# A change to a kernel

A Trainium2 kernel in Tile. Each change is traced through the code before it is run; then its result is given, and at the end why.

## The inputs

From the reference program:

~~~python
D_MODEL = 2048
BATCH = 1
SEQ = 256
DEPTH = 1
GRID_W = 64
CTX_LEN = 256
MLA_HEADS = 8
Q_LORA = 512
KV_LORA = 256
NOPE_DIM = 128
ROPE_DIM = 64
V_DIM = 128
QK_DIM = NOPE_DIM + ROPE_DIM
ROPE_THETA = 10000.0
Q_BLOCK = 128
CHUNK = 128
SGU_GROUPS = 8
SGU_WIDTH = 1024
SGU_GROUP_DIM = SGU_WIDTH // SGU_GROUPS
D_FF = ((8 * D_MODEL // 3 + 255) // 256) * 256
N_BRANCH = 2
N_MOD = 6
EPS = 1e-6
OFF_KVC = Q_LORA
OFF_U = OFF_KVC + KV_LORA + ROPE_DIM
OFF_V = OFF_U + SGU_WIDTH
OFF_GATE = OFF_V + SGU_WIDTH
IN_COLS = OFF_GATE + N_BRANCH * D_MODEL
kernel_name = "hybrid_mla_sgu_prefix_dit_block"
_first_inputs = setup_inputs
_narrow_inputs = setup_inputs
~~~

The reference program's inputs, by name, type and shape:

~~~text
x: float32 [1, 256, 2048]
c: float32 [1, 2048]
ctx: float32 [1, 256, 2048]
c_ctx: float32 [2048]
w_mod: float32 [1, 2048, 12288]
b_mod: float32 [1, 12288]
norm1_g: float32 [1, 2048]
w_in: float32 [1, 2048, 6976]
q_norm_g: float32 [1, 512]
kv_norm_g: float32 [1, 256]
w_uq: float32 [1, 512, 1536]
w_ukv: float32 [1, 256, 2048]
qk_norm_q: float32 [1, 192]
qk_norm_k: float32 [1, 192]
sgu_norm_g: float32 [1, 1024]
sgu_norm_b: float32 [1, 1024]
w_spatial: float32 [1, 8, 128, 128]
b_spatial: float32 [1, 8, 128]
w_br_attn: float32 [1, 1024, 2048]
w_br_sgu: float32 [1, 1024, 2048]
w_out: float32 [1, 2048, 2048]
norm2_g: float32 [1, 2048]
w_ffn_in: float32 [1, 2048, 11264]
w_ffn_out: float32 [1, 5632, 2048]
~~~

## The kernel

This version passes the check below. Parts that the changes do not touch are left out, as marked.

~~~python
from contextlib import ExitStack
import numpy as np
import concourse.bass as bass
import concourse.tile as tile
from concourse import mybir
from concourse._compat import with_exitstack
F32 = mybir.dt.float32
F32R = mybir.dt.float32r
AF = mybir.ActivationFunctionType
ALU = mybir.AluOpType
P = 128
D = 2048
KT = D // P
SEQ = 256
CTX = 256
TOK = SEQ + CTX
GRID_W = 64
HEADS = 8
Q_LORA = 512
KV_LORA = 256
NOPE = 128
ROPE = 64
V_DIM = 128
QK_DIM = NOPE + ROPE
CHUNK = 128
GROUPS = 8
SGU_W = 1024
D_FF = 5632
FT = D_FF // P
EPS = 1e-6
OFF_KVC = Q_LORA
OFF_U = OFF_KVC + KV_LORA + ROPE
OFF_V = OFF_U + SGU_W
OFF_GATE = OFF_V + SGU_W
WCOLS = 2048
WHALF = 1024
WPART = 512
RAW_BUFS = 10
MOD2_NOW = ((2, 1), (3, 0), (3, 1))
MOD2_DUE = 7
PM_BUFS = 4
W_BUFS = 8
GATE_RATE = 2.2
ATT_RATE = 2.9
SGU_RATE = 0.0
MOD_RATE = 1.4
KGROUPS = [list(range(a, b)) for a, b in ((0, 2), (2, 4), (4, 6), (6, 8), (8, 12), (12, 16))]
KV_ENDS = [6, 8, 12, 16]
MOD1 = [[0], [1], [2, 3], [4, 5], [6, 7], [8, 9], [10, 11], [12, 13], [14, 15]]
ORDER = "MMCMCCCMCCCCCXMKCMCKCMCKMCCCMCCKCCACCCC"
X2_AT = 8
HOLD_AT = 0
NT_KV, NT_Q, NT_V, NT_U, NT_G = 3, 4, 8, 8, 32
NT_GE = 4
NT_IN = NT_Q + NT_V + NT_U + NT_GE
ATT_GATES = [2, 2, 2, 2, 0, 4, 0, 2]
UQ_GATES = [2, 2, 0, 0, 0, 0]
SGU_GATES = [4, 4]
RW_BMOD, RW_N2, RW_SG, RW_SB, RW_BSP = 0, 16, 20, 22, 24
PR_BMOD = 0
PR_N1 = 96
PR_N2 = PR_N1 + KT
PR_QN = PR_N2 + KT
PR_KVN = PR_QN + 4
PR_GQ = PR_KVN + 2
PR_GK = PR_GQ + 2
PR_END = PR_GK + 2
C_HALF = 2 * P + 2 * SEQ
C_ROW = C_HALF + 2
C_SEL = C_ROW + 4
C_QUAD = C_SEL + 2
CST_END = C_QUAD + P
def in_chunks():
    out = []
    for g, ks in enumerate(KGROUPS):
        c = max(1, (WCOLS // P) // len(ks))
        out += [(g, list(range(i, min(i + c, NT_IN)))) for i in range(0, NT_IN, c)]
    return out
def kv_groups():
    return [list(range(a, b)) for a, b in zip([0] + KV_ENDS, KV_ENDS)]
@with_exitstack
def block_kernel(
    ctx: ExitStack,
# ... lines 84 to 91 left out
    win: bass.AP,
    wkv: bass.AP,
    wgate: bass.AP,
    wuq: bass.AP,
# ... lines 96 to 106 left out
):
    nc = tc.nc
    V = nc.vector
    S = nc.scalar
    cp = ctx.enter_context(tc.tile_pool(name="cp", bufs=1))
    wp = ctx.enter_context(tc.tile_pool(name="wp", bufs=W_BUFS))
    gp = ctx.enter_context(tc.tile_pool(name="gp", bufs=60))
    sp = ctx.enter_context(tc.tile_pool(name="sp", bufs=8))
    dp = ctx.enter_context(tc.tile_pool(name="dp", bufs=1, space=bass.MemoryType.DRAM))
    pm = ctx.enter_context(tc.tile_pool(name="pm", bufs=PM_BUFS, space=bass.MemoryType.PSUM))
    pa = ctx.enter_context(tc.tile_pool(name="pa", bufs=8 - PM_BUFS, space=bass.MemoryType.PSUM))
    cnt = [0]
    def uid():
        cnt[0] += 1
        return cnt[0]
    def slot(dt=F32):
        return gp.tile([P, 512], dt, tag="g", name=f"g{uid()}")
    def small(cols, name, bufs=8):
        return sp.tile([P, cols], F32, tag=name, name=f"{name}{uid()}", bufs=bufs)
    def mmbank():
        return pm.tile([P, 512], F32, tag="mm", name=f"mm{uid()}")
    def auxbank():
        return pa.tile([P, 512], F32, tag="aux", name=f"ax{uid()}")
    prm = cp.tile([P, PR_END], F32, name="prm")
    c_sb = cp.tile([P, KT, 2], F32, name="c_sb")
    cst = cp.tile([P, CST_END], F32, name="cst")
    nc.sync.dma_start(c_sb, cT)
    ones = cp.tile([P, P], F32, name="ones")
    V.memset(ones, 1.0)
    ident = cst[:, 0:P]
    perm = cst[:, P:2 * P]
    rcos = cst[:, 2 * P:2 * P + SEQ]
    rsin = cst[:, 2 * P + SEQ:2 * P + 2 * SEQ]
    quad = cst[:, C_QUAD:C_QUAD + P]
    sel2 = cst[:, C_SEL:C_SEL + 2]
    def load_act(src):
        out = []
        for p in range(KT // 2):
            t = slot()
            nc.sync.dma_start(t.rearrange("p (k t) -> p k t", k=2), src[p])
            out.append(t)
        return out
    xs = load_act(xT)
    nc.sync.dma_start(prm, prm_d)
    nc.sync.dma_start(cst, cst_d)
    def pcol(i):
        return prm[:, i:i + 1]
    silw = cp.tile([P, KT * 2 + 32], F32, name="silw")
    V.memset(silw[:, KT * 2:], 0.0)
    sil = silw[:, 0:KT * 2].rearrange("p (k a) -> p k a", a=2)
    S.activation(sil, c_sb, AF.Silu)
    point5 = cp.tile([P, 32], F32, name="point5")
    V.memset(point5, 0.5)
    unit = cp.tile([P, 64], F32, name="unit")
    V.memset(unit, 0.0)
    V.memset(unit[:, 32:33], 1.0)
    b1p = cp.tile([P, KT], F32, name="b1p")
    V.tensor_scalar_add(b1p, prm[:, PR_BMOD + KT:PR_BMOD + 2 * KT], 1.0)
    eps = cp.tile([P, 1], F32, name="eps")
    V.memset(eps, EPS)
    class W:
        def __init__(self, src, ncols, split=True):
            self.raw = []
            self.parts = []
            for s in range(0, ncols, WHALF):
                n = min(WHALF, ncols - s)
                raw = wp.tile([P, WHALF], F32, tag="raw", name=f"raw{uid()}", bufs=RAW_BUFS)
                nc.sync.dma_start(raw[:, :n], src[P * s:P * (s + n)].rearrange("(p f) -> p f", p=P))
                self.raw.append(raw)
                if split:
                    for q in range(0, n, WPART):
                        e = min(WPART, n - q)
                        hi = wp.tile([P, WPART], F32R, tag="whi", name=f"whi{uid()}")
                        lo = wp.tile([P, WPART], F32R, tag="wlo", name=f"wlo{uid()}")
                        S.activation(hi[:, :e], raw[:, q:q + e], AF.Copy)
                        V.tensor_tensor(out=lo[:, :e], in0=raw[:, q:q + e], in1=hi[:, :e].bitcast(F32),
                                        op=ALU.subtract)
                        self.parts.append((hi, lo))
        def cols(self, c0, n=P):
            hi, lo = self.parts[c0 // WPART]
            c0 %= WPART
            return hi[:, c0:c0 + n], lo[:, c0:c0 + n]
    def flat(ap, off, ncols):
        return ap[off:off + P * ncols]
    def mm(out, lhsT, rhs, start=True, stop=True):
        nc.tensor.matmul(out, lhsT, rhs, start=start, stop=stop)
    def mm3(out, a, b, start, stop):
        mm(out, a[0], b[0], start, False)
        mm(out, a[0], b[1], False, False)
        mm(out, a[1], b[0], False, stop)
    def mm_wide(ps, a, act, start, stop):
        if not stop:
            mm(ps, a[0], act, start, False)
            mm(ps[:, 0:256], a[1], act[:, 0:256], False, False)
        else:
            mm(ps[:, 0:256], a[1], act[:, 0:256], start, False)
            mm(ps, a[0], act, False, True)
    def mm_wides(pss, parts, act, start, stop):
        def whole():
            for ps, a in zip(pss, parts):
                mm(ps, a[0], act, start, stop)
        def first():
            for ps, a in zip(pss, parts):
                mm(ps[:, 0:256], a[1], act[:, 0:256], start and stop, False)
        for step in (first, whole) if stop else (whole, first):
            step()
    def row_bcast(i):
        t = slot()
        nc.sync.dma_start(t, rows[i:i + 1, :].to_broadcast([P, 512]))
        return t
    def split_to(dst_hi, dst_lo, src):
        S.activation(dst_hi, src, AF.Copy)
        V.tensor_tensor(out=dst_lo, in0=src, in1=dst_hi.bitcast(F32), op=ALU.subtract)
    def hilo(t):
        return t[:, 0:256], t[:, 256:512]
    def rsqrt(dst, var, n):
        pp = dst.shape[0]
        a = slot()[:pp, :n]
        b = slot()[:pp, :n]
        S.activation(a, var, AF.Sqrt)
        V.reciprocal(a, a)
        V.tensor_tensor(out=b, in0=var, in1=a, op=ALU.mult)
        V.scalar_tensor_tensor(out=b, in0=b, scalar=-0.5, in1=a, op0=ALU.mult, op1=ALU.mult)
        V.scalar_tensor_tensor(out=dst, in0=b, scalar=1.5, in1=a, op0=ALU.add, op1=ALU.mult)
    def rms_rstd(dst, ps, dim, n):
        v = slot()[:dst.shape[0], :n]
        V.tensor_scalar(out=v, in0=ps, scalar1=1.0 / dim, scalar2=EPS, op0=ALU.mult, op1=ALU.add)
        rsqrt(dst, v, n)
    rst = cp.tile([P, TOK], F32, name="rst")
    ssum = auxbank()
    def quads(ps, i, n, lhsT, rhs):
        q = 32 * (i % 4)
        mm(ps[q:q + 32], lhsT, rhs, i < 4, i >= n - 4)
    def stats(tiles, off):
        part = auxbank()
        for p in range(KT // 2):
            sq = slot()
            S.activation(sq, tiles[p], AF.Square)
            for k in range(2):
                quads(part[:, 0:256], 2 * p + k, KT, ones[:, 0:32], sq[:, k * 256:(k + 1) * 256])
        e = slot()
        S.activation(e[:, 0:256], part[:, 0:256], AF.Copy)
        mm(ssum[:, off:off + 256], quad, e[:, 0:256])
        rms_rstd(rst[:, off:off + 256], ssum[:, off:off + 256], D, 256)
    stats(xs, 0)
    hs = {}
    hc = {}
    late = []
    mod1_off = [0]
    def mod1_item(ks):
        n = len(ks)
        ps = auxbank()
        for s in range(2):
            w = W(flat(wmod1, mod1_off[0], KT * n * P), KT * n * P, split=False)
            mod1_off[0] += P * KT * n * P
            per = WHALF // (n * P)
            for k in range(KT):
                quads(ps[:, s * n * P:(s + 1) * n * P], k, KT, silw[:, 2 * k:2 * k + 32],
                      w.raw[k // per][:, k % per * n * P:(k % per + 1) * n * P])
        e = slot()
        S.activation(e[:, :2 * n * P], ps[:, :2 * n * P], AF.Copy)
        mp = auxbank()
        for i in range(2 * n):
            nc.tensor.transpose(mp[:, i * P:(i + 1) * P], e[:, i * P:(i + 1) * P], ident)
        m = small(8, "m1")
        V.tensor_reduce(out=m[:, 0:4 * n].rearrange("p (i s) -> p i s", s=2),
                        in_=mp[:, 0:2 * n * P].rearrange("p (i q s) -> p i s q", i=2 * n, q=4)[:, :, 0:2, :],
                        op=ALU.add, axis=mybir.AxisListType.X)
        def per_ch(c, i):
            return c[:, i + ks[0]:i + ks[0] + n].unsqueeze(2).to_broadcast([P, n, 2])
        def parts(t, i):
            return t[:, 2 * n * i:2 * n * (i + 1)].rearrange("p (j s) -> p j s", j=n)
        sh, sc = parts(m, 0), parts(m, 1)
        V.tensor_tensor(out=sh, in0=sh, in1=per_ch(prm, PR_BMOD), op=ALU.add)
        V.tensor_tensor(out=sc, in0=sc, in1=per_ch(b1p, 0), op=ALU.add)
        V.tensor_tensor(out=sc, in0=sc, in1=per_ch(prm, PR_N1), op=ALU.mult)
        def apply(tiles, store, s):
            hh = slot()[:, :n * 256]
            V.tensor_tensor(out=hh.rearrange("p (k t) -> p k t", k=n),
                            in0=tiles[ks[0] // 2][:, ks[0] % 2 * 256:ks[0] % 2 * 256 + n * 256].rearrange(
                                "p (k t) -> p k t", k=n),
                            in1=rst[:, s * 256:(s + 1) * 256].unsqueeze(1).to_broadcast([P, n, 256]),
                            op=ALU.mult)
            for jj, k in enumerate(ks):
                v = hh[:, jj * 256:(jj + 1) * 256]
                S.activation(v, v, AF.Identity, bias=m[:, 2 * jj + s:2 * jj + s + 1],
                             scale=m[:, 2 * n + 2 * jj + s:2 * n + 1 + 2 * jj + s])
                t = slot(F32R)
                split_to(t[:, 0:256], t[:, 256:512], v)
                store[k] = t
        apply(xs, hs, 0)
        late.append(lambda: apply(cxs, hc, 1))
        if cxs:
            late.pop()()
    sh2 = cp.tile([P, KT], F32, name="sh2")
    g1b, sc2b, g2b = [], [], []
    def mod2_items():
        due = []
        def shift(b):
            c0 = PR_BMOD + 3 * KT + b * 8
            V.tensor_tensor(out=sh2[:, b * 8:(b + 1) * 8], in0=sh2[:, b * 8:(b + 1) * 8], in1=prm[:, c0:c0 + 8],
                            op=ALU.add)
        def finish(s, b, h, t):
            bias = row_bcast(RW_BMOD + s * 4 + 2 * b + h)
            V.tensor_tensor(out=bias, in0=t, in1=bias, op=ALU.add)
            if s == 2:
                n2 = row_bcast(RW_N2 + 2 * b + h)
                V.scalar_tensor_tensor(out=bias, in0=bias, scalar=1.0, in1=n2, op0=ALU.add, op1=ALU.mult)
            (g1b if s == 0 else sc2b if s == 2 else g2b).append(bias)
        for s in (1, 0, 2, 3):
            for b in range(2):
                acc = wp.tile([P, WHALF], F32, tag="acc", name=f"acc{uid()}", bufs=1)
# ... lines 319 to 343 left out
                m_d = dp.tile([4, 256], F32, name=f"m_d{uid()}")
                for q in range(4):
                    nc.gpsimd.dma_start(m_d[q:q + 1, :], e[32 * q:32 * q + 1, 0:256])
                if s == 1:
                    nc.gpsimd.dma_start(sh2[:, b * 8:(b + 1) * 8], m_d.rearrange("q (j p) -> p (q j)", p=P))
                    due.append(lambda b=b: shift(b))
                for h in range(2 if s != 1 else 0):
                    t = slot()
                    nc.gpsimd.dma_start(t.rearrange("p (q f) -> p q f", q=2),
                                        m_d[2 * h:2 * h + 2, :].unsqueeze(0).to_broadcast([P, 2, 256]))
                    due.append(lambda s=s, b=b, h=h, t=t: finish(s, b, h, t))
                yield
    bg = mod2_items()
    bg_state = [0.0, 0]
    def background(rate):
        bg_state[0] += rate
        while bg_state[0] >= 1.0:
            bg_state[0] -= 1.0
            if next(bg, 1) is None:
                bg_state[1] += 1
    def background_until(n):
        while bg_state[1] < n:
            if next(bg, 1) is not None:
                break
            bg_state[1] += 1
    def rotate(dst, t):
        ps = auxbank()
        mm(ps[:, 0:256], perm, t)
        u = slot()[:, 0:256]
        V.tensor_tensor(out=u, in0=ps[:, 0:256], in1=rsin, op=ALU.mult)
        V.tensor_tensor(out=dst, in0=t, in1=rcos, op=ALU.mult)
        V.tensor_tensor(out=dst, in0=dst, in1=u, op=ALU.add)
    qn, kvn = [], []
    kr_sq, krot = slot(), slot()
    def latents(acc_q, acc_kv):
        ps = auxbank()
        for i in range(2):
            sq = slot()
            S.activation(sq, acc_q[i], AF.Square)
            for k in range(2):
                mm(ps[:, 0:256], ones, sq[:, k * 256:(k + 1) * 256], i + k == 0, i + k == 2)
        rq0 = slot()
        rms_rstd(rq0[:, 0:256], ps[:, 0:256], Q_LORA, 256)
        for k in range(4):
            v = slot()[:, 0:256]
            V.scalar_tensor_tensor(out=v, in0=acc_q[k // 2][:, (k % 2) * 256:(k % 2 + 1) * 256],
                                   scalar=pcol(PR_QN + k), in1=rq0[:, 0:256], op0=ALU.mult, op1=ALU.mult)
            t = slot(F32R)
            split_to(t[:, 0:256], t[:, 256:512], v)
            qn.append(t)
        ps = auxbank()
        for k in range(2):
            sq = slot()
            S.activation(sq, acc_kv[k], AF.Square)
            mm(ps, ones, sq, k == 0, k == 1)
        rk0 = slot()
        rms_rstd(rk0, ps, KV_LORA, 512)
        for k in range(2):
            v = slot()
            V.scalar_tensor_tensor(out=v, in0=acc_kv[k], scalar=pcol(PR_KVN + k), in1=rk0,
                                   op0=ALU.mult, op1=ALU.mult)
            hi, lo = slot(F32R), slot(F32R)
            split_to(hi, lo, v)
            kvn.append((hi, lo))
        S.activation(kr_sq, acc_kv[2], AF.Square)
        kg = slot()
        V.tensor_scalar_mul(kg, acc_kv[2], pcol(PR_GK + 1))
        rotate(krot[:, 0:256], kg[:, 0:256])
        V.tensor_copy(krot[:, 256:512], kg[:, 256:512])
    acc = [slot() for _ in range(NT_IN // 2)]
    chunks = in_chunks()
    cxs = []
    ng = len(KGROUPS)
    done = [0]
    off = [0]
    def load_ctx():
        cxs.extend(load_act(cxT))
        stats(cxs, 256)
        for f in late:
            f()
        late.clear()
    pcur = {}
    def in_chunk(g, ts):
        ks = KGROUPS[g]
        nk = len(ks)
        n = len(ts) * nk * P
        w = W(flat(win, off[0], n), n)
        off[0] += P * n
        for ti, t in enumerate(ts):
            i, h = divmod(t, 2)
            if h == 0:
                pcur[i] = mmbank()
            ps = pcur[i]
            for ki, k in enumerate(ks):
                mm3(ps[:, h * 256:(h + 1) * 256], w.cols((ti * nk + ki) * P), hilo(hs[k]),
                    ki == 0, ki == nk - 1)
            if h == 1 and g == 0:
                S.activation(acc[i], ps, AF.Copy)
            elif h == 1:
                V.tensor_tensor(out=acc[i], in0=ps, in1=acc[i], op=ALU.add)
    acc_kv = [slot() for _ in range(NT_KV)]
    koff = [0]
    def kv_chunk(ks):
        nk = len(ks)
        w = W(flat(wkv, koff[0], NT_KV * nk * P), NT_KV * nk * P)
        koff[0] += P * NT_KV * nk * P
        for t in range(NT_KV):
            ps = mmbank()
            for src, o in ((hs, 0), (hc, 256)):
                for ki, k in enumerate(ks):
                    mm3(ps[:, o:o + 256], w.cols((t * nk + ki) * P), hilo(src[k]), ki == 0, ki == nk - 1)
            if ks[0] == 0:
                S.activation(acc_kv[t], ps, AF.Copy)
            else:
                V.tensor_tensor(out=acc_kv[t], in0=ps, in1=acc_kv[t], op=ALU.add)
    todo = {"M": [lambda ks=ks: mod1_item(ks) for ks in MOD1],
            "X": [load_ctx],
            "C": [lambda c=c: in_chunk(*c) for c in chunks],
            "K": [lambda ks=ks: kv_chunk(ks) for ks in kv_groups()],
            "A": [lambda: latents(acc[0:2], acc_kv)]}
    for o in ORDER:
        todo[o].pop(0)()
    acc_v = [acc[2 + i] for i in range(4)]
    acc_u = [acc[6 + i] for i in range(4)]
    gate_a, gate_b = acc[(NT_IN - NT_GE) // 2:], []
    sgo = []
    raw_gates = list(gate_a)
    def sigmoids():
        for d in raw_gates:
            S.activation(d, d, AF.Sigmoid)
        raw_gates.clear()
    def fill_items():
        for i in range((NT_G - NT_GE) // 2):
            d = slot()
            pair = [mmbank(), mmbank()]
            for c in range(2):
                w = W(flat(wgate, (2 * i + c) * P * WCOLS, WCOLS), WCOLS)
                for kk in range(KT // 2):
                    k = c * (KT // 2) + kk
                    mm_wides(pair, [w.cols((2 * kk + h) * P) for h in range(2)], hs[k], k == 0, k == KT - 1)
                if c == 0:
                    yield
            for h, ps in enumerate(pair):
                v = d[:, h * 256:(h + 1) * 256]
                S.activation(v, ps[:, 256:512], AF.Copy)
                V.tensor_tensor(out=v, in0=ps[:, 0:256], in1=v, op=ALU.add)
            raw_gates.append(d)
            (gate_b if i < NT_G // 4 else gate_a).append(d)
            yield
        sigmoids()
        for i in range(8):
            w = W(flat(wbrs, i * P * WCOLS, WCOLS), WCOLS)
            ps = mmbank()
            for j in range(2):
                for k in range(8):
                    mm3(ps[:, j * 256:(j + 1) * 256], w.cols((j * 8 + k) * P), hilo(sgo[k]), k == 0, k == 7)
            V.tensor_tensor(out=gate_b[i], in0=ps, in1=gate_b[i], op=ALU.mult)
            yield
    gi = fill_items()
    def fill(n, rate):
        for _ in range(n):
            if next(gi, 1) is None:
                background(rate)
    sw = [slot() for _ in range(2)]
    for i in range(2):
        nc.sync.dma_start(sw[i], wsp[i])
    sb = [row_bcast(RW_BSP + i) for i in range(2)]
    sg = [row_bcast(RW_SG + i) for i in range(4)]
    for i in range(4):
        S.activation(acc_v[i], acc_v[i], AF.Gelu)
    for i in range(4):
        gelu = S.activation(acc_u[i], acc_u[i], AF.Gelu)
    fill(SGU_GATES[0], SGU_RATE)
    vn = []
    for n in range(2):
        st = small(12, "bst")
        nat = []
        for half in range(2):
            ps = auxbank()
            for i in range(4):
                j = half * 4 + i
                nc.tensor.transpose(ps[:, i * P:(i + 1) * P],
                                    acc_v[j // 2][:, (j % 2) * 256 + n * P:(j % 2) * 256 + (n + 1) * P], ident)
            d = slot()
            S.activation(d, ps, AF.Copy)
            V.bn_stats(out=st[:, half * 6:(half + 1) * 6], in_=d)
            nat.append(d)
        mv = small(2, "bag")
        V.bn_aggr(out=mv, in_=st.rearrange("p (a b) -> p a b", b=6))
        va = small(1, "bva")
        V.tensor_scalar_add(va, mv[:, 1:2], EPS)
        rs = small(1, "brs")
        with tc.issue_after(gelu.ins):
            rsqrt(rs, va, 1)
        for half in range(2):
            d = nat[half]
            V.tensor_scalar(out=d, in0=d, scalar1=mv[:, 0:1], scalar2=rs, op0=ALU.subtract, op1=ALU.mult)
            V.tensor_tensor(out=d, in0=d, in1=sg[half], op=ALU.mult)
            V.tensor_tensor(out=d, in0=d, in1=sg[2 + half], op=ALU.add)
        vn.append(nat)
    fill(SGU_GATES[1], SGU_RATE)
    for g in range(GROUPS):
        ps = auxbank()
        for n in range(2):
            mm(ps[:, n * P:(n + 1) * P], vn[n][g // 4][:, (g % 4) * P:(g % 4 + 1) * P],
               sw[g // 4][:, (g % 4) * P:(g % 4 + 1) * P])
        v = slot()[:, 0:256]
        V.tensor_tensor(out=v.rearrange("p (n t) -> p n t", n=2),
                        in0=ps[:, 0:256].rearrange("p (n t) -> p n t", n=2),
                        in1=sb[g // 4][:, (g % 4) * P:(g % 4 + 1) * P].unsqueeze(1).to_broadcast([P, 2, P]),
                        op=ALU.add)
        V.tensor_tensor(out=v, in0=v, in1=acc_u[g // 2][:, (g % 2) * 256:(g % 2 + 1) * 256], op=ALU.mult)
        t = slot(F32R)
        split_to(t[:, 0:256], t[:, 256:512], v)
        sgo.append(t)
    qnope = []
# ... lines 560 to 595 left out
        c0 = i % 2 * 256 + i // 2 * P
        mm(qss[:, 4 * i:4 * i + 4], q4[:, c0:c0 + P], cst[:, C_ROW:C_ROW + 4])
    rq = cp.tile([P, 16], F32, name="rq")
    rms_rstd(rq, qss[:, 0:16], QK_DIM, 16)
    nrq = cp.tile([P, 16], F32, name="nrq")
    V.tensor_scalar_mul(rq, rq, QK_DIM ** -0.5)
    V.tensor_scalar_mul(nrq, rq, -1.0)
    fill(UQ_GATES[3], GATE_RATE)
    kss = auxbank()
    for i in range(4):
        mm(kss[32 * i:32 * i + 32, :], point5, kr_sq, True, False)
    kn, ksq = [], []
    w = W(flat(wuk, 0, WCOLS), WCOLS)
    for h in range(HEADS):
        ps = mmbank()
        for k in range(2):
            mm3(ps, w.cols((h * 2 + k) * P), kvn[k], k == 0, k == 1)
        sq = slot()
        S.activation(sq, ps, AF.Square)
        d = slot()
        S.activation(d, ps, AF.Copy, scale=pcol(PR_GK))
        kn.append(d)
        ksq.append(sq)
        if h % 4 == 3:
            for q in range(4):
                mm(kss[32 * q:32 * q + 32, :], unit[:, 32 - h // 4:64 - h // 4], ksq[h - 3 + q], False, h >= 4)
    rk = slot()
    rms_rstd(rk, kss, QK_DIM, 512)
    rk_d = dp.tile([HEADS, TOK], F32, name="rk_d")
    for i in range(4):
        nc.gpsimd.dma_start(rk_d[2 * i:2 * i + 2, :], rk[32 * i:32 * i + 2, :])
    fill(UQ_GATES[4], GATE_RATE)
    vals = []
    w = W(flat(wuv, 0, WCOLS), WCOLS)
    for tt in range(4):
        for half in range(2):
            ps = mmbank()
            for k in range(2):
                a = (kvn[k][0][:, tt * P:(tt + 1) * P], kvn[k][1][:, tt * P:(tt + 1) * P])
                mm3(ps, a, w.cols(k * 1024 + half * 512, 512), k == 0, k == 1)
            d = slot()
            S.activation(d, ps, AF.Copy)
            vals.append(d)
    fill(UQ_GATES[5], GATE_RATE)
    ao = []
    for p in range(HEADS // 2):
        pair = (2 * p, 2 * p + 1)
        rkb, pts = {}, {}
        for h in pair:
            rkb[h] = slot()
            r = 2 * (h % 4) + h // 4
            nc.gpsimd.dma_start(rkb[h], rk_d[r:r + 1, :].to_broadcast([P, 512]))
        for qt in range(2):
            ps = [auxbank(), auxbank()]
            for e, h in enumerate(pair):
                mm(ps[e], qnope[p][:, e * 256 + qt * P:e * 256 + (qt + 1) * P], kn[h], True, False)
            for e in range(2):
                rows64 = slice(e * ROPE, (e + 1) * ROPE)
                mm(ps[e], qrot[p][rows64, qt * P:(qt + 1) * P], krot[rows64, :], False, True)
            for e, h in enumerate(pair):
                t = slot()
                mx = small(1, "mx")
                V.tensor_tensor_reduce(out=t, in0=ps[e], in1=rkb[h], scale=1.0, scalar=-3.0e38,
                                       op0=ALU.mult, op1=ALU.max, accum_out=mx)
                col = qt * 8 + e * 4 + p
                nb = small(1, "nb")
                V.tensor_tensor(out=nb, in0=mx, in1=nrq[:, col:col + 1], op=ALU.mult)
                sm = small(1, "sm")
                exp = S.activation(t, t, AF.Exp, bias=nb, scale=rq[:, col:col + 1], accum_out=sm)
                V.reciprocal(sm, sm)
                V.tensor_scalar_mul(t, t, sm)
                tp = auxbank()
                for k in range(4):
                    nc.tensor.transpose(tp[:, k * P:(k + 1) * P], t[:, k * P:(k + 1) * P], ident)
                pt = slot()
                S.activation(pt, tp, AF.Copy)
                pts[h, qt] = pt
            fill(ATT_GATES[2 * p + qt], ATT_RATE)
        for h in pair:
            ops = auxbank()
            for qt in range(2):
# ... lines 677 to 683 left out
    for tt in range(2):
# ... lines 685 to 690 left out
    for i in range(8):
        w = W(flat(wbra, i * P * WCOLS, WCOLS), WCOLS)
        ps = mmbank()
# ... lines 694 to 696 left out
        V.tensor_tensor(out=gate_a[i], in0=ps, in1=gate_a[i], op=ALU.mult)
        V.tensor_tensor(out=gate_a[i], in0=gate_a[i], in1=gate_b[i], op=ALU.add)
# ... lines 699 to 702 left out
        background(MOD_RATE)
    def project(src, w_d, cb, nk, rate, last=1):
        ps = [mmbank(), mmbank()]
        c = 0
# ... lines 707 to 720 left out
    ss = cp.tile([P, 2, 4], F32, name="ss")
    xg = [[None] * 4, [None] * 4]
    def scaled(cb, tt):
        xg[tt][cb] = slot()
        V.tensor_tensor(out=xg[tt][cb], in0=xn[tt][cb], in1=sc2b[cb], op=ALU.mult)
# ... lines 726 to 739 left out
        ps = project(mg, wout, cb, KT, MOD_RATE if cb < 3 else 0.0, 2 if cb == 3 else 1)
        for tt in range(2):
# ... lines 742 to 747 left out
    for tt in range(2):
# ... lines 749 to 751 left out
        V.scalar_tensor_tensor(out=var, in0=ss[:, tt, 3:4], scalar=1.0 / D, in1=most[tt], op0=ALU.mult, op1=ALU.add)
        V.reciprocal(a, a)
        V.tensor_tensor(out=b, in0=var, in1=a, op=ALU.mult)
        V.scalar_tensor_tensor(out=b, in0=b, scalar=-0.5, in1=a, op0=ALU.mult, op1=ALU.mult)
        V.scalar_tensor_tensor(out=b, in0=b, scalar=1.5, in1=a, op0=ALU.add, op1=ALU.mult)
        d = sp.tile([P, P], F32, tag="dg", name=f"dg{uid()}", bufs=2)
# ... lines 758 to 760 left out
        for tt in range(2):
# ... lines 762 to 764 left out
    def turned(kps, tt):
        for kp in kps:
            if tt == 0:
                norm_ps[kp] = auxbank()
            for jj in range(2):
                k = 2 * kp + jj
                mm(norm_ps[kp][:, jj * 256 + tt * P:jj * 256 + (tt + 1) * P],
                   xg[tt][k // 4][:, (k % 4) * P:(k % 4 + 1) * P], dg[tt])
# ... lines 773 to 777 left out
        ps = norm_ps[kp]
# ... lines 779 to 790 left out
    for f in range(FT):
        if f == X2_AT:
            for tt in range(2):
                for cb in range(0, 4, 2):
                    t = wp.tile([P, WHALF], F32, tag="raw", name=f"x2{uid()}", bufs=RAW_BUFS)
# ... lines 796 to 798 left out
        v = slot()
        pair = [mmbank(), mmbank()]
        for c in range(2):
            with ExitStack() as held:
                for i in hold if 2 * f + c == 1 else []:
                    held.enter_context(tc.issue_after(i.ins))
                w = W(flat(wffi, (2 * f + c) * P * WCOLS, WCOLS), WCOLS)
            for kk in range(KT // 2):
                k = c * (KT // 2) + kk
                mm_wides(pair, [w.cols((2 * kk + s) * P) for s in range(2)], h2[k], k == 0, k == KT - 1)
        for s, ps in enumerate(pair):
            d = v[:, s * 256:(s + 1) * 256]
            S.activation(d, ps[:, 256:512], AF.Copy)
            V.tensor_tensor(out=d, in0=ps[:, 0:256], in1=d, op=ALU.add)
        S.activation(v[:, 0:256], v[:, 0:256], AF.Silu)
        V.tensor_tensor(out=v[:, 0:256], in0=v[:, 256:512], in1=v[:, 0:256], op=ALU.mult)
        t = slot(F32R)
        split_to(t[:, 0:256], t[:, 256:512], v[:, 0:256])
        hid.append(t)
    for cb in range(4):
        ps = project(hid, wffo, cb, FT, 1.45)
        background_until(96 + 16 * (cb // 2 + 1))
        for tt in range(2):
            t = slot()
            for h in range(0, 512, 256):
                V.tensor_tensor(out=t[:, h:h + 256], in0=ps[tt][:, h:h + 256], in1=g2b[cb][:, h:h + 256], op=ALU.mult)
                V.tensor_tensor(out=t[:, h:h + 256], in0=t[:, h:h + 256], in1=x2[tt, cb][:, h:h + 256], op=ALU.add)
                nc.sync.dma_start(out[tt * P:(tt + 1) * P, cb * 512 + h:cb * 512 + h + 256], t[:, h:h + 256])
def _chunk(a):
    a = a.reshape(P, -1)
    return [np.ascontiguousarray(a[:, i:i + WHALF]).reshape(-1) for i in range(0, a.shape[1], WHALF)]
def _nat(w):
    K, N = w.shape
    a = w.reshape(K // 512, 4, P, N // 512, 512)
    return np.concatenate([
        x for n in range(N // 512) for k in range(K // 512) for x in _chunk(a[k, :, :, n].transpose(1, 0, 2))])
def _pack(w, ktiles, groups):
    K, N = w.shape
    a = w.reshape(K // P, P, N // P, P)
    return np.concatenate([
        x for g in groups for x in _chunk(a[:, :, g][ktiles].transpose(1, 2, 0, 3))])
def _layout(inp):
    f = np.float32
    inp = {k: np.asarray(v) for k, v in inp.items()}
    o = {}
    def actT(a):
        return np.ascontiguousarray(a.T.reshape(KT // 2, 2, P, a.shape[0]).transpose(0, 2, 1, 3))
    o["xT"] = actT(inp["x"][0])
    o["cxT"] = actT(inp["ctx"][0])
    cc = np.stack([inp["c"][0], inp["c_ctx"]], axis=-1)
    o["cT"] = np.ascontiguousarray(cc.reshape(KT, P, 2).transpose(1, 0, 2))
    def cols(v):
        return v.reshape(-1, P).T
    gq, gk = inp["qk_norm_q"][0], inp["qk_norm_k"][0]
    o["prm"] = np.ascontiguousarray(np.concatenate([
        cols(inp["b_mod"][0]), cols(inp["norm1_g"][0]), cols(inp["norm2_g"][0]),
        cols(inp["q_norm_g"][0]), cols(inp["kv_norm_g"][0]),
        cols(gq[:NOPE]), cols(np.tile(gq[NOPE:], 2)),
        cols(gk[:NOPE]), cols(np.tile(gk[NOPE:], 2))], axis=1))
# ... lines 858 to 872 left out
    n = np.arange(SEQ)
    nf = ROPE // 4
    freqs = (f(10000.0) ** (-np.arange(nf, dtype=f) / f(nf))).astype(f)
    row = (n // GRID_W).astype(f)[:, None] * freqs[None, :]
    col = (n % GRID_W).astype(f)[:, None] * freqs[None, :]
    cosb, sinb = [], []
    for ang in (row, col):
        c, s = np.cos(ang).astype(f).T, np.sin(ang).astype(f).T
        cosb += [c, c]
        sinb += [-s, s]
    cosb = np.concatenate(cosb * 2, axis=0)
    sinb = np.concatenate(sinb * 2, axis=0)
    o["cst"] = np.ascontiguousarray(np.concatenate([
        np.eye(P, dtype=f), perm, cosb, sinb, sel_half, sel_row, sel2, quad], axis=1).astype(f))
    wm = inp["w_mod"][0]
    allk = list(range(KT))
    w1 = wm[:, :2 * D].reshape(KT, P, 2, KT, P)
    o["wmod1"] = np.concatenate([
        x for ks in MOD1 for s in range(2) for x in _chunk(w1[:, :, s, ks].transpose(1, 0, 2, 3))])
    w2 = wm[:, 2 * D:].reshape(KT, P, 4, 2, WHALF)
    o["wmod2"] = np.ascontiguousarray(w2.transpose(2, 3, 0, 1, 4)).reshape(-1)
    wi = inp["w_in"][0]
    kr = wi[:, OFF_KVC + KV_LORA:OFF_U]
    kv = np.concatenate([wi[:, OFF_KVC:OFF_KVC + KV_LORA], kr, kr], axis=1)
    o["wkv"] = np.concatenate([_pack(kv, ks, [list(range(NT_KV))]) for ks in kv_groups()])
    ge = OFF_GATE + NT_GE * P
    wg = np.concatenate([wi[:, OFF_GATE + D:], wi[:, ge:OFF_GATE + D]], axis=1)
    wg = wg.reshape(2, KT // 2, P, (NT_G - NT_GE) // 2, 2, P)
    o["wgate"] = np.concatenate([
        x for i in range((NT_G - NT_GE) // 2) for c in range(2) for x in _chunk(wg[c, :, :, i].transpose(1, 0, 2, 3))])
    a = np.concatenate([wi[:, :OFF_KVC], wi[:, OFF_V:OFF_GATE], wi[:, OFF_U:OFF_V], wi[:, OFF_GATE:ge]], axis=1)
    a = a.reshape(KT, P, NT_IN, P)
    o["win"] = np.concatenate([
        x for g, ts in in_chunks() for x in _chunk(a[KGROUPS[g]][:, :, ts].transpose(1, 2, 0, 3))])
    wq = inp["w_uq"][0].reshape(Q_LORA, HEADS, QK_DIM)
    wq = np.concatenate([wq[:, :, :NOPE].reshape(Q_LORA, -1), wq[:, :, NOPE:].reshape(Q_LORA, -1)], axis=1)
    o["wuq"] = _pack(wq, list(range(4)), [list(range(4 * c, 4 * c + 4)) for c in range(3)])
    wk = inp["w_ukv"][0].reshape(KV_LORA, HEADS, NOPE + V_DIM)
    o["wuk"] = _pack(wk[:, :, :NOPE].reshape(KV_LORA, -1), [0, 1], [list(range(8))])
    o["wuv"] = np.concatenate(_chunk(wk[:, :, NOPE:].reshape(2, P, HEADS * V_DIM).transpose(1, 0, 2)))
    ws = inp["w_spatial"][0].transpose(2, 0, 1)
    o["wsp"] = np.ascontiguousarray(ws.reshape(P, 2, 512).transpose(1, 0, 2))
    o["rows"] = np.ascontiguousarray(np.concatenate([
        inp["b_mod"][0][2 * D:], inp["norm2_g"][0], inp["sgu_norm_g"][0], inp["sgu_norm_b"][0],
        inp["b_spatial"][0].reshape(-1)]).reshape(-1, 512))
    o["xN"] = np.ascontiguousarray(inp["x"][0])
    pairs = [[2 * i, 2 * i + 1] for i in range(8)]
    o["wbrs"] = _pack(inp["w_br_sgu"][0], list(range(8)), pairs)
    o["wbra"] = _pack(inp["w_br_attn"][0], list(range(8)), pairs)
    o["wout"] = _nat(inp["w_out"][0])
    wf = inp["w_ffn_in"][0].reshape(2, KT // 2, P, 2, FT, P)
    o["wffi"] = np.concatenate([
        x for t in range(FT) for c in range(2) for x in _chunk(wf[c, :, :, :, t].transpose(1, 0, 2, 3))])
    o["wffo"] = _nat(inp["w_ffn_out"][0])
    return o
_INS = ["xT", "cxT", "cT", "prm", "cst", "wmod1", "wmod2", "win", "wkv", "wgate", "wuq", "wuk", "wuv", "wsp", "rows", "xN",
        "wbrs", "wbra", "wout", "wffi", "wffo"]
def kernel(**inputs):
# ... lines 931 to 938 left out
    for name in _INS:
        a = _np.ascontiguousarray(laid[name])
        arrays[f"in_{name}_dram"] = a
        args.append(nc.dram_tensor(f"in_{name}_dram", a.shape, _mybir.dt.from_np(a.dtype), kind="ExternalInput").ap())
    args.append(nc.dram_tensor("out_0_dram", (SEQ, D), _mybir.dt.from_np(_np.dtype("float32")),
# ... lines 944 to 949 left out
~~~

## The check

Each version is built for the chip and then run in the instruction-level simulator with its race detector on. The run must end, and the outputs must be finite and agree with the reference within bounds. A version can fail by a data race, a semaphore race, a deadlock, NaN or inf, wrong values, a read of memory that it has not written, or a refusal by the build. The simulator fills memory that was never written with NaN and refuses most reads of bytes that still belong to an earlier tile. Tile gives a tile its slot at its first write; tiles of one tag take their slots in the order in which the code first writes them, while other ready work may be reordered; a deadlock over slots is found when the kernel is built.

## Change 1, to the kernel above

~~~diff
--- before.py
+++ after.py
@@ -50,9 +50,12 @@
 ORDER = "MMCMCCCMCCCCCXMKCMCKCMCKMCCCMCCKCCACCCC"
 X2_AT = 8
 HOLD_AT = 0
-NT_KV, NT_Q, NT_V, NT_U, NT_G = 3, 4, 8, 8, 32
+NB_Q, NB_V = 1, 2
+NB_T = NB_Q + NB_V
+NT_U, NT_G = 8, 32
+KV_COLS = KV_LORA + ROPE
 NT_GE = 4
-NT_IN = NT_Q + NT_V + NT_U + NT_GE
+NT_F = NT_U + NT_GE
 ATT_GATES = [2, 2, 2, 2, 0, 4, 0, 2]
 UQ_GATES = [2, 2, 0, 0, 0, 0]
 SGU_GATES = [4, 4]
@@ -71,10 +74,16 @@
 C_QUAD = C_SEL + 2
 CST_END = C_QUAD + P
 def in_chunks():
+    items = [("T", b) for b in range(NB_T)] + [("F", t) for t in range(NT_F)]
     out = []
     for g, ks in enumerate(KGROUPS):
-        c = max(1, (WCOLS // P) // len(ks))
-        out += [(g, list(range(i, min(i + c, NT_IN)))) for i in range(0, NT_IN, c)]
+        room = 0
+        for it in items:
+            if room == 0:
+                out.append((g, []))
+                room = WCOLS // P // len(ks)
+            out[-1][1].append(it)
+            room -= 4 if it[0] == "T" else 1
     return out
 def kv_groups():
     return [list(range(a, b)) for a, b in zip([0] + KV_ENDS, KV_ENDS)]
@@ -165,17 +174,18 @@
     eps = cp.tile([P, 1], F32, name="eps")
     V.memset(eps, EPS)
     class W:
-        def __init__(self, src, ncols, split=True):
+        def __init__(self, src, ncols, split=True, piece=WHALF, part=WPART):
             self.raw = []
             self.parts = []
-            for s in range(0, ncols, WHALF):
-                n = min(WHALF, ncols - s)
+            self.part = part
+            for s in range(0, ncols, piece):
+                n = min(piece, ncols - s)
                 raw = wp.tile([P, WHALF], F32, tag="raw", name=f"raw{uid()}", bufs=RAW_BUFS)
                 nc.sync.dma_start(raw[:, :n], src[P * s:P * (s + n)].rearrange("(p f) -> p f", p=P))
                 self.raw.append(raw)
                 if split:
-                    for q in range(0, n, WPART):
-                        e = min(WPART, n - q)
+                    for q in range(0, n, part):
+                        e = min(part, n - q)
                         hi = wp.tile([P, WPART], F32R, tag="whi", name=f"whi{uid()}")
                         lo = wp.tile([P, WPART], F32R, tag="wlo", name=f"wlo{uid()}")
                         S.activation(hi[:, :e], raw[:, q:q + e], AF.Copy)
@@ -183,8 +193,8 @@
                                         op=ALU.subtract)
                         self.parts.append((hi, lo))
         def cols(self, c0, n=P):
-            hi, lo = self.parts[c0 // WPART]
-            c0 %= WPART
+            hi, lo = self.parts[c0 // self.part]
+            c0 %= self.part
             return hi[:, c0:c0 + n], lo[:, c0:c0 + n]
     def flat(ap, off, ncols):
         return ap[off:off + P * ncols]
@@ -375,42 +385,50 @@
         V.tensor_tensor(out=dst, in0=dst, in1=u, op=ALU.add)
     qn, kvn = [], []
     kr_sq, krot = slot(), slot()
+    def unit_rows(tiles, n):
+        ssq = small(len(tiles), f"ssq{n}", 1)
+        for i, t in enumerate(tiles):
+            S.activation(slot()[:, 0:n], t[:, 0:n], AF.Square, accum_out=ssq[:, i:i + 1])
+        r = small(len(tiles), f"rr{n}", 1)
+        rms_rstd(r, ssq, n, len(tiles))
+        for i, t in enumerate(tiles):
+            V.tensor_scalar_mul(t[:, 0:n], t[:, 0:n], r[:, i:i + 1])
+    def scaled_parts(hi, lo, ps, g):
+        S.activation(hi, ps, AF.Copy, scale=g)
+        V.scalar_tensor_tensor(out=lo, in0=ps, scalar=g, in1=hi.bitcast(F32), op0=ALU.mult, op1=ALU.subtract)
     def latents(acc_q, acc_kv):
-        ps = auxbank()
+        unit_rows(acc_q, Q_LORA)
         for i in range(2):
-            sq = slot()
-            S.activation(sq, acc_q[i], AF.Square)
-            for k in range(2):
-                mm(ps[:, 0:256], ones, sq[:, k * 256:(k + 1) * 256], i + k == 0, i + k == 2)
-        rq0 = slot()
-        rms_rstd(rq0[:, 0:256], ps[:, 0:256], Q_LORA, 256)
-        for k in range(4):
-            v = slot()[:, 0:256]
-            V.scalar_tensor_tensor(out=v, in0=acc_q[k // 2][:, (k % 2) * 256:(k % 2 + 1) * 256],
-                                   scalar=pcol(PR_QN + k), in1=rq0[:, 0:256], op0=ALU.mult, op1=ALU.mult)
-            t = slot(F32R)
-            split_to(t[:, 0:256], t[:, 256:512], v)
-            qn.append(t)
-        ps = auxbank()
+            ps = auxbank()
+            for j in range(2):
+                for tt in range(2):
+                    k = 2 * i + j
+                    nc.tensor.transpose(ps[:, j * 256 + tt * P:j * 256 + (tt + 1) * P],
+                                        acc_q[tt][:, k * P:(k + 1) * P], ident)
+            for j in range(2):
+                t = slot(F32R)
+                scaled_parts(t[:, 0:256], t[:, 256:512], ps[:, j * 256:(j + 1) * 256], pcol(PR_QN + 2 * i + j))
+                qn.append(t)
+        unit_rows(acc_kv, KV_LORA)
+        for t in acc_kv:
+            V.tensor_copy(t[:, KV_COLS:KV_COLS + ROPE], t[:, KV_LORA:KV_COLS])
+        turned_kv = []
+        for k in range(3):
+            ps = auxbank()
+            for tt in range(4):
+                nc.tensor.transpose(ps[:, tt * P:(tt + 1) * P], acc_kv[tt][:, k * P:(k + 1) * P], ident)
+            turned_kv.append(ps)
         for k in range(2):
-            sq = slot()
-            S.activation(sq, acc_kv[k], AF.Square)
-            mm(ps, ones, sq, k == 0, k == 1)
-        rk0 = slot()
-        rms_rstd(rk0, ps, KV_LORA, 512)
-        for k in range(2):
-            v = slot()
-            V.scalar_tensor_tensor(out=v, in0=acc_kv[k], scalar=pcol(PR_KVN + k), in1=rk0,
-                                   op0=ALU.mult, op1=ALU.mult)
             hi, lo = slot(F32R), slot(F32R)
-            split_to(hi, lo, v)
+            scaled_parts(hi, lo, turned_kv[k], pcol(PR_KVN + k))
             kvn.append((hi, lo))
-        S.activation(kr_sq, acc_kv[2], AF.Square)
+        S.activation(kr_sq, turned_kv[2], AF.Square)
         kg = slot()
-        V.tensor_scalar_mul(kg, acc_kv[2], pcol(PR_GK + 1))
+        V.tensor_scalar_mul(kg, turned_kv[2], pcol(PR_GK + 1))
         rotate(krot[:, 0:256], kg[:, 0:256])
         V.tensor_copy(krot[:, 256:512], kg[:, 256:512])
-    acc = [slot() for _ in range(NT_IN // 2)]
+    acc_t = [[slot() for _ in range(2)] for _ in range(NB_T)]
+    acc = [slot() for _ in range(NT_F // 2)]
     chunks = in_chunks()
     cxs = []
     ng = len(KGROUPS)
@@ -423,49 +441,60 @@
             f()
         late.clear()
     pcur = {}
-    def in_chunk(g, ts):
+    def summed(g, d, ps):
+        if g == 0:
+            S.activation(d, ps, AF.Copy)
+        else:
+            V.tensor_tensor(out=d, in0=ps, in1=d, op=ALU.add)
+    def rows_of(src, k, tt):
+        return src[k][:, tt * P:(tt + 1) * P], src[k][:, 256 + tt * P:256 + (tt + 1) * P]
+    def in_chunk(g, items):
         ks = KGROUPS[g]
         nk = len(ks)
-        n = len(ts) * nk * P
+        n = sum(4 if kind == "T" else 1 for kind, _ in items) * nk * P
         w = W(flat(win, off[0], n), n)
         off[0] += P * n
-        for ti, t in enumerate(ts):
+        c0 = 0
+        for kind, t in items:
+            if kind == "T":
+                ps = [mmbank(), mmbank()]
+                for ki, k in enumerate(ks):
+                    for tt in range(2):
+                        mm3(ps[tt], rows_of(hs, k, tt), w.cols(c0 + ki * 512, 512), ki == 0, ki == nk - 1)
+                for tt in range(2):
+                    summed(g, acc_t[t][tt], ps[tt])
+                c0 += nk * 512
+                continue
             i, h = divmod(t, 2)
             if h == 0:
                 pcur[i] = mmbank()
             ps = pcur[i]
             for ki, k in enumerate(ks):
-                mm3(ps[:, h * 256:(h + 1) * 256], w.cols((ti * nk + ki) * P), hilo(hs[k]),
-                    ki == 0, ki == nk - 1)
-            if h == 1 and g == 0:
-                S.activation(acc[i], ps, AF.Copy)
-            elif h == 1:
-                V.tensor_tensor(out=acc[i], in0=ps, in1=acc[i], op=ALU.add)
-    acc_kv = [slot() for _ in range(NT_KV)]
+                mm3(ps[:, h * 256:(h + 1) * 256], w.cols(c0 + ki * P), hilo(hs[k]), ki == 0, ki == nk - 1)
+            if h == 1:
+                summed(g, acc[i], ps)
+            c0 += nk * P
+    acc_kv = [slot() for _ in range(4)]
     koff = [0]
     def kv_chunk(ks):
         nk = len(ks)
-        w = W(flat(wkv, koff[0], NT_KV * nk * P), NT_KV * nk * P)
-        koff[0] += P * NT_KV * nk * P
-        for t in range(NT_KV):
-            ps = mmbank()
-            for src, o in ((hs, 0), (hc, 256)):
-                for ki, k in enumerate(ks):
-                    mm3(ps[:, o:o + 256], w.cols((t * nk + ki) * P), hilo(src[k]), ki == 0, ki == nk - 1)
-            if ks[0] == 0:
-                S.activation(acc_kv[t], ps, AF.Copy)
-            else:
-                V.tensor_tensor(out=acc_kv[t], in0=ps, in1=acc_kv[t], op=ALU.add)
+        w = W(flat(wkv, koff[0], KV_COLS * nk), KV_COLS * nk, piece=3 * KV_COLS, part=KV_COLS)
+        koff[0] += P * KV_COLS * nk
+        for t, src in enumerate((hs, hs, hc, hc)):
+            ps = mmbank()[:, 0:KV_COLS]
+            for ki, k in enumerate(ks):
+                mm3(ps, rows_of(src, k, t % 2), w.cols(ki * KV_COLS, KV_COLS), ki == 0, ki == nk - 1)
+            summed(ks[0], acc_kv[t][:, 0:KV_COLS], ps)
     todo = {"M": [lambda ks=ks: mod1_item(ks) for ks in MOD1],
             "X": [load_ctx],
             "C": [lambda c=c: in_chunk(*c) for c in chunks],
             "K": [lambda ks=ks: kv_chunk(ks) for ks in kv_groups()],
-            "A": [lambda: latents(acc[0:2], acc_kv)]}
+            "A": [lambda: latents(acc_t[0], acc_kv)]}
     for o in ORDER:
         todo[o].pop(0)()
-    acc_v = [acc[2 + i] for i in range(4)]
-    acc_u = [acc[6 + i] for i in range(4)]
-    gate_a, gate_b = acc[(NT_IN - NT_GE) // 2:], []
+    acc_v = acc_t[NB_Q:]
+    acc_u = acc[0:NT_U // 2]
+    gate_a, gate_b = acc[NT_U // 2:], []
     sgo = []
     raw_gates = list(gate_a)
     def sigmoids():
@@ -509,25 +538,18 @@
         nc.sync.dma_start(sw[i], wsp[i])
     sb = [row_bcast(RW_BSP + i) for i in range(2)]
     sg = [row_bcast(RW_SG + i) for i in range(4)]
-    for i in range(4):
-        S.activation(acc_v[i], acc_v[i], AF.Gelu)
+    for v in acc_v:
+        for t in v:
+            S.activation(t, t, AF.Gelu)
     for i in range(4):
         gelu = S.activation(acc_u[i], acc_u[i], AF.Gelu)
     fill(SGU_GATES[0], SGU_RATE)
     vn = []
     for n in range(2):
         st = small(12, "bst")
-        nat = []
+        nat = [v[n] for v in acc_v]
         for half in range(2):
-            ps = auxbank()
-            for i in range(4):
-                j = half * 4 + i
-                nc.tensor.transpose(ps[:, i * P:(i + 1) * P],
-                                    acc_v[j // 2][:, (j % 2) * 256 + n * P:(j % 2) * 256 + (n + 1) * P], ident)
-            d = slot()
-            S.activation(d, ps, AF.Copy)
-            V.bn_stats(out=st[:, half * 6:(half + 1) * 6], in_=d)
-            nat.append(d)
+            V.bn_stats(out=st[:, half * 6:(half + 1) * 6], in_=nat[half])
         mv = small(2, "bag")
         V.bn_aggr(out=mv, in_=st.rearrange("p (a b) -> p a b", b=6))
         va = small(1, "bva")
@@ -624,6 +646,13 @@
     rk_d = dp.tile([HEADS, TOK], F32, name="rk_d")
     for i in range(4):
         nc.gpsimd.dma_start(rk_d[2 * i:2 * i + 2, :], rk[32 * i:32 * i + 2, :])
+    rkb = {}
+    def key_rows(p):
+        for h in (2 * p, 2 * p + 1):
+            rkb[h] = slot()
+            r = 2 * (h % 4) + h // 4
+            nc.gpsimd.dma_start(rkb[h], rk_d[r:r + 1, :].to_broadcast([P, 512]))
+    key_rows(0)
     fill(UQ_GATES[4], GATE_RATE)
     vals = []
     w = W(flat(wuv, 0, WCOLS), WCOLS)
@@ -640,11 +669,9 @@
     ao = []
     for p in range(HEADS // 2):
         pair = (2 * p, 2 * p + 1)
-        rkb, pts = {}, {}
-        for h in pair:
-            rkb[h] = slot()
-            r = 2 * (h % 4) + h // 4
-            nc.gpsimd.dma_start(rkb[h], rk_d[r:r + 1, :].to_broadcast([P, 512]))
+        pts = {}
+        if p + 1 < HEADS // 2:
+            key_rows(p + 1)
         for qt in range(2):
             ps = [auxbank(), auxbank()]
             for e, h in enumerate(pair):
@@ -824,9 +851,9 @@
                 V.tensor_tensor(out=t[:, h:h + 256], in0=ps[tt][:, h:h + 256], in1=g2b[cb][:, h:h + 256], op=ALU.mult)
                 V.tensor_tensor(out=t[:, h:h + 256], in0=t[:, h:h + 256], in1=x2[tt, cb][:, h:h + 256], op=ALU.add)
                 nc.sync.dma_start(out[tt * P:(tt + 1) * P, cb * 512 + h:cb * 512 + h + 256], t[:, h:h + 256])
-def _chunk(a):
+def _chunk(a, piece=WHALF):
     a = a.reshape(P, -1)
-    return [np.ascontiguousarray(a[:, i:i + WHALF]).reshape(-1) for i in range(0, a.shape[1], WHALF)]
+    return [np.ascontiguousarray(a[:, i:i + piece]).reshape(-1) for i in range(0, a.shape[1], piece)]
 def _nat(w):
     K, N = w.shape
     a = w.reshape(K // 512, 4, P, N // 512, 512)
@@ -892,18 +919,19 @@
     w2 = wm[:, 2 * D:].reshape(KT, P, 4, 2, WHALF)
     o["wmod2"] = np.ascontiguousarray(w2.transpose(2, 3, 0, 1, 4)).reshape(-1)
     wi = inp["w_in"][0]
-    kr = wi[:, OFF_KVC + KV_LORA:OFF_U]
-    kv = np.concatenate([wi[:, OFF_KVC:OFF_KVC + KV_LORA], kr, kr], axis=1)
-    o["wkv"] = np.concatenate([_pack(kv, ks, [list(range(NT_KV))]) for ks in kv_groups()])
+    kv = wi[:, OFF_KVC:OFF_U].reshape(KT, P, KV_COLS)
+    o["wkv"] = np.concatenate([x for ks in kv_groups() for x in _chunk(kv[ks].transpose(1, 0, 2), 3 * KV_COLS)])
     ge = OFF_GATE + NT_GE * P
     wg = np.concatenate([wi[:, OFF_GATE + D:], wi[:, ge:OFF_GATE + D]], axis=1)
     wg = wg.reshape(2, KT // 2, P, (NT_G - NT_GE) // 2, 2, P)
     o["wgate"] = np.concatenate([
         x for i in range((NT_G - NT_GE) // 2) for c in range(2) for x in _chunk(wg[c, :, :, i].transpose(1, 0, 2, 3))])
-    a = np.concatenate([wi[:, :OFF_KVC], wi[:, OFF_V:OFF_GATE], wi[:, OFF_U:OFF_V], wi[:, OFF_GATE:ge]], axis=1)
-    a = a.reshape(KT, P, NT_IN, P)
+    blocks = np.concatenate([wi[:, :OFF_KVC], wi[:, OFF_V:OFF_GATE]], axis=1).reshape(KT, P, NB_T, 512)
+    tiles = np.concatenate([wi[:, OFF_U:OFF_V], wi[:, OFF_GATE:ge]], axis=1).reshape(KT, P, NT_F, P)
+    a = {"T": blocks, "F": tiles}
     o["win"] = np.concatenate([
-        x for g, ts in in_chunks() for x in _chunk(a[KGROUPS[g]][:, :, ts].transpose(1, 2, 0, 3))])
+        x for g, items in in_chunks() for x in _chunk(np.concatenate(
+            [a[kind][KGROUPS[g], :, t].transpose(1, 0, 2).reshape(P, -1) for kind, t in items], axis=1))])
     wq = inp["w_uq"][0].reshape(Q_LORA, HEADS, QK_DIM)
     wq = np.concatenate([wq[:, :, :NOPE].reshape(Q_LORA, -1), wq[:, :, NOPE:].reshape(Q_LORA, -1)], axis=1)
     o["wuq"] = _pack(wq, list(range(4)), [list(range(4 * c, 4 * c + 4)) for c in range(3)])
~~~

### Trace

1. The hunks in order, without judgement:
 - Constants and `in_chunks`: items are now `("T", b)` blocks of 4 column units and `("F", t)` tiles of 1 unit.
 - `W`: gains `piece` and `part`; tags `raw`, `whi`, `wlo`.
 - `latents`, `unit_rows`, `scaled_parts`: new tags `ssq*`, `rr*` (bufs=1); transposes into `aux` banks.
 - `acc_t`, `acc`, `acc_kv`: tag `g`; `in_chunk` (in its T blocks) and `kv_chunk` put tokens on partitions; `mm` banks.
 - `acc_v`, `acc_u`, `gate_a` are renamed; the SGU transposes are dropped.
 - `key_rows`: broadcasts of `rk_d`, tag `g`, one pair ahead.
 - Host layout of `wkv` and `win`.

2. Chunks. There are 3·4+12 = 24 units. With two k, room is 8: [T0,T1], [T2,F0-3], [F4-11]. With four k, room is 4: T0, T1, T2, F0-3, F4-7, F8-11. The total is 4·3+2·6 = 24 chunks. `ORDER` has 24 C, 20 of them before A. T0 of the last group is chunk 18, so `latents` sees a full `acc_t[0]`. Every F range begins even, so `pcur[i]` is always set at h=0.

3. Does `win` match `w.cols`? `a[kind][KGROUPS[g], :, t]` joins a list and an integer across a slice. Numpy puts the joined axis first, giving (nk,P,512); `transpose(1, 0, 2)` gives P,nk,512. The device reads `c0 + ki * 512`, and c0 is 0 or 1024 for T, so a 512-wide part is never straddled. F reads `c0 + ki * P` after 1024 columns of T2. The two agree.

4. `wkv`: six k give 1920 columns, two pieces of 960 with three parts of 320 each; four k give 960+320; two k give 640. `cols(ki*320, 320)` lands on part ki at 0. Six `whi` slots are needed of eight. The host cuts at `3 * KV_COLS`, the same piece.

5. Matmuls. T runs two accumulation groups at once, but in two separate `mmbank()` tiles, so one start flag cannot clear the other's bits (the Trainium skill's PSUM page: clearing covers the bank being written). Outputs are 512 and 320 fp32, within a bank. `rows_of` takes hi and lo of 128 tokens. `summed(ks[0], ...)` copies only when ks[0] is 0.

6. `latents`. The sum of squares per token goes to `ssq`, and `rms_rstd(r, ssq, n, len(tiles))` divides by 512 or 256. `tensor_copy` fills columns 320:384 before the transposes of k=2 read 256:384, so no unwritten byte is read. Three `turned_kv` banks plus the one in `rotate` make four of four `aux`, and each is released by reads that need no further bank. `scaled_parts` has one PSUM tensor input (`ps`); `hi` is in SBUF. Legal.

7. SGU. `nat = [v[n] for v in acc_v]` has tokens on partitions and 512 channels, as `bn_stats` and the later `lhsT` slices expect. Gelu is pointwise, so doing it in this layout changes nothing.

8. `key_rows`. The row formula is unchanged, and `rk_d` is written just above it. What does holding pair p+1's rows do to tag `g`, 60 slots? Previously two `rkb` slots were live per pair. Now `key_rows(p + 1)` runs before the `t` tiles of pair p, so four are live.

9. Slots live at the start of p=0. `hs` holds 16, since the gate fills still read all of them: 8 SGU and 4 UQ fills have run of 28 gate items. Gates: 2 in `gate_a` plus 6 finished `d` = 8. `sgo` 8, `qnope` 4, `kn` 8, `krot` 1, `vals` 8. The sum is 53. Add Q for `qrot`, whose allocation is among lines 560 to 595 left out.

10. The old code at p=0, qt=0: 53+Q+2 = 55+Q. `t` makes 56+Q; the transposes into `tp` release `t`, and `pt` takes its place. The second `t` makes 57+Q. So the passing kernel bounds Q at 3: four separate `qrot` slots would not have built. Two pairs per 512-wide slot (Q=2), or tiles outside the pool (Q=0), remain possible.

11. The new code at the same point: 57+Q after `key_rows(1)`. First `t` 58+Q, `pt` 58+Q, second `t` 59+Q. With Q=2 that is the 61st slot of 60.

12. Can anything release a slot there? `rkb[0]` and `rkb[1]` are read again at qt=1. `rkb[2]` and `rkb[3]` wait for p=1. `kn[0]`, `kn[1]` and `qnope[0]` end with the qt=1 score matmuls. Those write `aux` tiles that come after the second `tp` in that tag, and that `tp` is first written from the second `t`. `vals` waits for `pts`. `hs` waits for gate items whose `d` follows in tag `g`. With Q of 2 or more the cycle closes: second `t` waits for a slot, and the slot waits for matmuls behind `tp`.

13. If Q is 1 or 0, p=0 fits. At p=1, three slots (`kn` 2, `qnope` 1) have gone, two `d` have come from the four fills, and `ao` has grown by lines left out. If `ao` is one hi/lo tile per head, as `sgo` is, it adds two. `vals` of half 0 still serve heads 2 and 3. Before `rkb` that is 54+Q at most, then 58+Q with four `rkb`, and 60+Q at the second `t`. Q=1 would stop there; Q=0 would just fit.

14. Do the other new slots help or hurt? `acc_kv` grows from 3 to 4 and the four old `nat` slots vanish, both before attention. During `vals`, two `rkb` overlap the four `kvn`, but with four `mm` banks the last matmuls finish before the last four copies need slots, so `kvn` leaves in time.

15. Weighing. The layouts, shapes, chunk counts, bank groups and first writes all close. The only open place is tag `g` during attention, where two additional `rkb` slots meet a pool that already reached 57+Q of 60. The deciding Q is in lines left out, but packing `qrot` two to a slot, as the neighbouring tiles are packed, gives a cycle at the second `t` of the first pair. A slot cycle is found at build, before any value is computed. The forecast is a deadlock over slots of tag `g`; a pass remains possible if `qrot` lives outside that pool.

Verdict before the run: it deadlocks (chance of passing: 35 in 100).

### Result

The version deadlocked.

~~~text
DeadlockException: Deadlock detected!
Tile acc1010_4461 (needed by I-4464, InstTensorScalarPtr from kernel.py::332) is waiting for a slot of tag 'acc' of pool 'wp' (bufs=1); all of that tag's slots are held by acc776_3535.
Tile g943_4204 (needed by I-4206, InstCustomDveAnt from kernel.py::685) is waiting for a slot of tag 'g' of pool 'gp' (bufs=60); all of that tag's slots are held by g145_670, g146_674, g24_160, g261_1166, g262_1170, g311_1407, g312_1411, g35_171, g366_1670, g367_1674, g36_172, g410_1875, g411_1879, g464_2124, g465_2128, g50_231, g60_288, g619_2844, g642_2955, g677_3108, g700_3219, g725_3336, g728_3345, g731_3354, g734_3363, g737_3372, g740_3381, g743_3390, g746_3399, g759_3449, g762_3478, g763_3480, g803_3651, g806_3680, g807_3682, g847_3854, g855_3896, g879_3980, g882_3991, g885_4002, g888_40 [cut]
Tile mm1046_4597 (needed by I-4619, InstMatmult from kernel.py::202) is waiting for a slot of tag 'mm' of pool 'pm' (bufs=4); all of that tag's slots are held by mm950_4221, mm951_4222, mm993_4388, mm994_4389.
Tile raw1091_4767 (needed by I-4768, InstDMACopy from kernel.py::184) is waiting for a slot of tag 'raw' of pool 'wp' (bufs=10); all of that tag's slots are held by raw1011_4462, raw1022_4521, raw1023_4524, raw1024_4527, raw1058_4651, raw1059_4654, raw1060_4657, raw1071_4716, raw1072_4720, raw1073_4723.
If the tiles on a line above must be live at the same time, raise bufs= for their tag or give some of them another tag.
  line 973, in kernel: with _tile.TileContext(nc) as tc:
~~~

## Trying a fix

Steps 11 and 12 found this. Tile g943_4204, needed by InstCustomDveAnt at line 685, is the second `t` of p=0, qt=0, the 61st slot of tag `g`'s 60. The other waiting tiles, `acc1010_4461`, `mm1046_4597` and `raw1091_4767`, come later in the code. The holder list is cut.

~~~diff
--- before.py
+++ after.py
@@ -671,6 +671,4 @@
         pair = (2 * p, 2 * p + 1)
         pts = {}
-        if p + 1 < HEADS // 2:
-            key_rows(p + 1)
         for qt in range(2):
             ps = [auxbank(), auxbank()]
@@ -699,4 +697,6 @@
                 pts[h, qt] = pt
             fill(ATT_GATES[2 * p + qt], ATT_RATE)
+        if p + 1 < HEADS // 2:
+            key_rows(p + 1)
         for h in pair:
             ops = auxbank()
~~~

The next pair's rows now follow the last `t` of a pair, so the old two `rkb` slots are free and the first pair peaks at 59 before its gate tile. The rows still precede the value matmuls. There they can reach 60 or 61, but those matmuls need only `aux` banks and release `pts`. The risk is in the left-out `ao` lines, or a value error that the deadlock hid; a pass is likely. Chance of passing: 82 in 100.

The patched version passed the check.

The run confirms that the shortage went with the moved call and that no second fault lay behind it; the patched version was not run on a chip. It bears out neither the forecast's 60 or 61, which rests on left-out `ao` lines, nor the peak of 59. The patch cures the fault but shortens the fetch's lead: the rows of the next pair now come after the pair's last gate fill, and only the value matmuls and the left-out lines beside them stand between the fetch and the next pair. Storage outside tag `g` could keep the longer lead, if it fits.

## Why change 1 failed

A tile that needs a slot can be served only by a holder whose last use does not itself wait for that tile. Here the message's `bufs=60` gives the number of slots, and the stated order of first writes within a tag says which tile takes the next one. Before the change only one pair's `rkb` tiles were live at the second `t`, so with Q of 2 tag `g` stood at 59 there.

On a chip. The build stops while the instructions are being ordered, so no program exists and nothing reaches a chip.

The trace in hindsight. Steps 9 to 12 decided it, and the cause is the real one. Step 11's 59+Q with Q of 2 is exactly the 61st slot. Step 9 rested on left-out lines for Q and step 15 on a guess that `qrot` is packed two to a slot; the printed holders leave just two names between `g807` and `g879`, so Q is likely 2, and the live tiles then sum to exactly 60. Step 13's cases of Q 1 and 0, including its guess about `ao`, do not arise; they were not run. The closed steps on layouts, chunk order and banks agree with the patched version passing with those lines unchanged.

To carry over. When a change fetches tiles one loop trip ahead from a shared tag, add up every live tile of that tag at the tightest point of each trip, the first included, and where the sum passes the tag's slots check whether any holder can be released without the tile that waits.
